# A change to a kernel

A Trainium2 kernel in raw Bass. Each change is traced through the code before it is run; then its result is given, and at the end why.

## The inputs

From the reference program:

~~~python
D_MODEL = 2048
BATCH = 1
SEQ = 256
DEPTH = 1
MIX_WIDTH = D_MODEL
RWKV_WIDTH = MIX_WIDTH // 2
RWKV_HEAD_DIM = 64
RWKV_HEADS = RWKV_WIDTH // RWKV_HEAD_DIM
DECAY_LORA = max(32, int(round(1.8 * RWKV_WIDTH ** 0.5 / 32)) * 32)
AAA_LORA = max(32, int(round(1.8 * RWKV_WIDTH ** 0.5 / 32)) * 32)
GATE_LORA = max(32, int(round(0.6 * RWKV_WIDTH ** 0.8 / 32)) * 32)
RWKV_COLS = 3 * RWKV_WIDTH + DECAY_LORA + AAA_LORA + GATE_LORA
DIFF_WIDTH = MIX_WIDTH - RWKV_WIDTH
DIFF_HEAD_DIM = 64
DIFF_V_DIM = 2 * DIFF_HEAD_DIM
DIFF_HEADS = DIFF_WIDTH // DIFF_V_DIM
DIFF_COLS = 3 * DIFF_WIDTH
IN_COLS = RWKV_COLS + DIFF_COLS
D_FF = 4 * D_MODEL
ROPE_THETA = 10000.0
Q_BLOCK = 128
LN_EPS = 1e-5
RWKV_GN_EPS = 64e-5
SUBLN_EPS = 1e-5
DEEPNORM_ALPHA = (2 * DEPTH) ** 0.25
DEEPNORM_BETA = (8 * DEPTH) ** -0.25
kernel_name = "hymba_rwkv7_diffattn_deepnorm"
~~~

The reference program's inputs, by name, type and shape:

~~~text
x: float32 [1, 256, 2048]
positions: int32 [1, 256]
w_in: float32 [1, 2048, 6432]
mu_shift: float32 [1, 3360]
rwkv_w0: float32 [1, 1024]
rwkv_w_up: float32 [1, 64, 1024]
rwkv_a0: float32 [1, 1024]
rwkv_a_up: float32 [1, 64, 1024]
rwkv_g_up: float32 [1, 160, 1024]
rwkv_k_k: float32 [1, 1024]
rwkv_k_a: float32 [1, 1024]
rwkv_r_k: float32 [1, 16, 64]
rwkv_gn_gain: float32 [1, 1024]
rwkv_gn_bias: float32 [1, 1024]
diff_lambda_q1: float32 [1, 64]
diff_lambda_k1: float32 [1, 64]
diff_lambda_q2: float32 [1, 64]
diff_lambda_k2: float32 [1, 64]
diff_subln_gain: float32 [1, 128]
w_out: float32 [1, 2048, 2048]
ln1_gain: float32 [1, 2048]
ln1_bias: float32 [1, 2048]
w_ff1: float32 [1, 2048, 8192]
w_ff2: float32 [1, 8192, 2048]
ln2_gain: float32 [1, 2048]
ln2_bias: float32 [1, 2048]
~~~

## The kernel

This version passes the check below. Parts that the changes do not touch are left out, as marked.

~~~python
import math
from contextlib import ExitStack
import numpy as np
import concourse.bass as bass
from concourse import mybir
ALU = mybir.AluOpType
ACT = mybir.ActivationFunctionType
F32 = mybir.dt.float32
F32R = mybir.dt.float32r
I32 = mybir.dt.int32
AX_X = mybir.AxisListType.X
P = 128
# ... lines 13 to 18 left out
NB = RW // P
DH = 8
KT = D // P
C = 64
NC = S // C
# ... lines 24 to 30 left out
UNITS = 32
# ... lines 32 to 50 left out
C_CSU, C_CIU, C_CID = 4 * P, 4 * P + C, 4 * P + 2 * C
# ... lines 52 to 60 left out
    same = p // C == q // C
# ... lines 62 to 84 left out
        at = C_SEL + b * P
# ... lines 86 to 89 left out
def build(nc, t):
    ctx = ExitStack()
    with ctx:
        BASE, SL_BYTES = 16512, 8192
        SMALL = BASE + 25 * SL_BYTES
        def at(name, slot, shape, dtype=F32, byte=0):
            return nc.alloc_sbuf_tensor_at(name, shape, dtype, offset=BASE + slot * SL_BYTES + byte)
        def small(name, col, shape, dtype=F32):
            return nc.alloc_sbuf_tensor_at(name, shape, dtype, offset=SMALL + 4 * col)
        def sem(name):
            return ctx.enter_context(nc.semaphore(name))
# ... lines 101 to 108 left out
        aup = at("aup", 12, [P, RW], byte=4096)
        sig = at("sig", 13, [P, TT_, RW])
        kr = at("kr", 14, [P, NB, TT_, 2, P])
        e2 = at("e2", 16, [P, NB, S])
        bt = at("bt", 17, [P, NB, S])
        krv = at("krv", 18, [P, 3 * NB, S])
        ki = at("ki", 21, [P, NB, S])
        qk = at("qk", 22, [P, 2 * DH, S])
        xstage = at("xstage", 22, [P, KT, S])
        vd = at("vd", 24, [P, TT_, RW])
        cosb = at("cosb", 24, [P, S])
        sinb = at("sinb", 24, [P, S], byte=1024)
        angt = [at(f"angt{i}", 24, [P, S], byte=2048 + 1024 * i) for i in range(3)]
        posi = at("posi", 24, [P, S], I32, byte=5120)
        rot = at("rot", 12, [P, 2, S])
        sqt = at("sqt", 13, [P, 2, S])
        inv = at("inv", 13, [P, 2, S], byte=2048)
        rkt_ = at("rkt_", 13, [P, 2, S], byte=4096)
        yt = at("yt", 13, [P, NB, S])
        oshi = [at("oshi0", 16, [P, NB, S], F32R), at("oshi1", 14, [P, NB, S], F32R)]
        oslo = [at("oslo0", 17, [P, NB, S], F32R), at("oslo1", 15, [P, NB, S], F32R)]
        gate_s = at("gate_s", 8, [P, NB, S])
        amask = at("amask", 12, [P, 3 * P], byte=2048)
        lamv = at("lamv", 12, [P, 4, HD], byte=3584)
        lamt = at("lamt", 12, [P, 2, HD], byte=4608)
        sm = at("sm", 13, [P, 2, 3 * P])
        pr = at("pr", 13, [P, 2, 3 * P], byte=3072)
        att = at("att", 13, [P, 3 * P], byte=6144)
        attT = [at(f"attT{h}", 16, [P, 3 * P], byte=1536 * h) for h in range(5)]
        attT += [at(f"attT{h}", 12, [P, 3 * P], byte=5120 + 1536 * (h - 5)) for h in (5, 6)]
        attT += [at("attT7", 22, [P, 3 * P])]
        otok = at("otok", 23, [P, TT_, RW])
        osq = [at(f"osq{a}", 22, [P, 4, P], byte=2048 + 2048 * a) for a in range(TT_)]
        osum = small("osum", 888, [P, TT_, DH])
        levc = at("levc", 13, [P, N_LEV, C], byte=6144)
        ATs = [at("AT01", 24, [P, UNITS // 2, C], byte=2048), at("AT23", 13, [P, UNITS // 2, C])]
# ... lines 145 to 150 stand in the diff
        ktm = at("ktm", 24, [P, NB, TT_, P])
        z1 = at("z1", 22, [P, NB, TT_, P])
        um = at("um", 23, [P, NB, TT_, P])
        kttm = at("kttm", 11, [P, NB, TT_, P])
        pm = at("pm", 20, [P, UNITS, C])
        mt = [None, at("mt1", 11, [P, NB, C]), at("mt2", 11, [P, NB, C], byte=2048)]
        st = [None] + [at(f"st{c}", 8, [P, NB, C], byte=2048 * (c - 1)) for c in range(1, NC)]
        rbt = at("rbt", 12, [P, UNITS, C])
        rkt = at("rkt", 13, [P, UNITS, C])
        sel16 = at("sel16", 21, [2 * NB, NB, P])
        ginv = at("ginv", 21, [2 * NB, S], byte=4096)
        sumg = at("sumg", 21, [P, 32], byte=5120)
        yf = at("yf", 20, [P, NB, S])
        gup = at("gup", 10, [P, 2, RW])
        gsq = at("gsq", 24, [P, NB, S])
        xres = at("xres", 22, [P, TT_, D])
        x1f = at("x1f", 16, [P, KT, S])
        whi_end, wlo_end = at("whi_end", 10, [P, SLAB], F32R), at("wlo_end", 11, [P, SLAB], F32R)
        gain1 = at("gain1", 12, [P, D])
        bias1 = at("bias1", 13, [P, D])
        hid = at("hid", 14, [P, DFF // P, S])
        gain2 = at("gain2", 8, [P, D])
        bias2 = at("bias2", 9, [P, D])
        cst = small("cst", 0, [P, C_SMALL])
        lncol = small("lncol", C_SMALL, [P, 2, KT])
        vec = small("vec", 768, [P, V_ALL])
        wt = small("wt", 888, [65, S])
        wa = small("wa", 888 + 256, [P, S])
        sg = [small(f"sg{i}", 888 + 512 + 256 * i, [P, S]) for i in range(2)]
        hs = small("hs", 888, [P, 2, S])
        shi = [at(f"shi{i}", 24, [P, 2, S], F32R, byte=2048 * i) for i in range(2)]
        slo = [at(f"slo{i}", 24, [P, 2, S], F32R, byte=4096 + 2048 * i) for i in range(2)]
# ... lines 183 to 185 left out
        sums = small("sums", 1960, [P, 2, 4])
# ... lines 187 to 190 left out
        ps = ctx.enter_context(nc.psum_tensor("ps", [P, 8, 512], F32))
        s_stage = [sem(f"stage_loaded{i}") for i in range(NST)]
        s_hi, s_lo, s_used = sem("hi_ready"), sem("lo_ready"), sem("slab_used")
        s_free, s_mix = sem("acc_free"), sem("mix_scaled")
        s_x = [sem(f"x_loaded{i}") for i in range(4)]
        s_xhi, s_xlo = sem("act_hi_ready"), sem("act_lo_ready")
        s_cst, s_pos, s_attc, s_levc, s_gup = (
            sem("consts_loaded"), sem("positions_loaded"), sem("attention_consts_loaded"),
            sem("level_masks_loaded"), sem("gate_up_loaded"))
        s_ln1c, s_ln2c, s_xres, s_out = (
            sem("ln1_vectors_loaded"), sem("ln2_vectors_loaded"), sem("x_reloaded"), sem("output_stored"))
        s_vecl, s_lncol = sem("vectors_loaded"), sem("ln1_columns_loaded")
        s_vec, s_lup = sem("vectors_ready"), sem("lora_weights_loaded")
        s_lora, s_z, s_sig = sem("lora_activated"), sem("decay_logits"), sem("decay_sigmoid")
        s_item, s_itemd, s_gam = sem("rate_or_cumsum"), sem("rate_or_cumsum_done"), sem("chunk_decay_kept")
        s_ang, s_sin, s_tab = sem("angle_step"), sem("sines_ready"), sem("rotary_tables_ready")
        s_rotc, s_rotm, s_rotd = sem("rot_copied"), sem("rot_multiplied"), sem("rotary_done")
        s_sq, s_ss, s_nrm = sem("kk_squares"), sem("kk_sums"), sem("kk_norms")
        s_ew = sem("elementwise_step")
        s_rk, s_bon, s_kk, s_pl = sem("bonus_terms"), sem("bonus_sums"), sem("kk_ready"), sem("pool_step")
        s_bonv = sem("bonus_ready")
        s_vdc = sem("v_copied")
        s_lamd = sem("lambda_step")
        s_lame = sem("lambda_exps")
        s_sc, s_smd, s_exp, s_at, s_atc, s_o, s_oc = (
            sem("scores_ready"), sem("masked_scores_ready"), sem("probs_ready"), sem("attention_transposed"),
            sem("attention_T_copied"), sem("four_heads_out"), sem("four_heads_copied"))
        s_attn, s_attd = sem("attention_ready"), sem("attention_step")
        s_osum, s_osd, s_orc, s_on, s_ot = (
            sem("head_square_sums"), sem("head_roots"), sem("head_inverses"), sem("heads_normalised"),
            sem("heads_turned"))
        s_ohi, s_olo = [sem("diff_hi_ready"), sem("rwkv_hi_ready")], [sem("diff_lo_ready"), sem("rwkv_lo_ready")]
# ... lines 223 to 228 stand in the diff
        s_trd = sem("transposed_copied_vector")
        s_pp, s_pc, s_up, s_uc = sem("p_products"), sem("p_copied"), sem("u_products"), sem("u_ready")
        s_mt, s_mtd, s_rp, s_rd = sem("step_products"), sem("step_ready"), sem("read_products"), sem("read_ready")
        s_w, s_ms, s_st, s_yp = sem("state_inputs"), sem("state_products"), sem("state_ready"), sem("y_first_products")
        s_y, s_yc = sem("y_products"), sem("y_copied")
        s_sumg, s_sel16, s_ginv, s_bc = (
            sem("norm_windows_loaded"), sem("norm_rows_loaded"), sem("gn_inverses"), sem("gn_spread"))
        s_gs = sem("gate_copied")
        s_mean, s_cen, s_gsq, s_var, s_sd, s_gn, s_gate, s_yg = (
            sem("gn_means"), sem("gn_centred"), sem("gn_squares"), sem("gn_vars"), sem("gn_roots"),
            sem("gn_step"), sem("gate_ready"), sem("rwkv_out_ready"))
        s_ahi, s_alo = sem("moving_hi_ready"), sem("moving_lo_ready")
        s_row, s_ln, s_std, s_rs, s_nrmq, s_nrmd, s_gq, s_lnd, s_lnp, s_lnk = (
            sem("row_sums_ready"), sem("ln_moments"), sem("ln_roots"), sem("ln_scales"), sem("ln_normalised"), sem("ln_normalised_vector"),
            sem("ln_gained"), sem("ln_done_vector"), sem("ln_done_pool"), sem("ln_chain"))
        s_pg = sem("ln_gained_pool")
        s_xt, s_x1h, s_x1f, s_x1l = sem("x1_transposed"), sem("x1_hi"), sem("x1_scaled"), sem("x1_lo")
        s_x1v = sem("x1_lo_vector")
        s_plow, s_psum = sem("projection_low_copied"), sem("projection_summed")
        s_low, s_sum, s_ff = sem("low_half_copied"), sem("hidden_summed"), sem("hidden_ready")
        block = ctx.enter_context(nc.Block())
        def col(v, n=0):
            return vec[:, v + n:v + n + 1]
        def vcol(v, blk):
            return vec[:, bass.ds(blk + v, 1)]
        def over(ap, n):
            return ap.unsqueeze(1).broadcast_to([ap.shape[0], n, ap.shape[1]])
        def f(ap):
            return ap.bitcast(F32)
        SU, IU, ID = cst[:, C_SU:C_SU + P], cst[:, C_IU:C_IU + P], cst[:, C_ID:C_ID + P]
        BD = cst[:, C_BD:C_BD + P]
        CSU, CIU, CID = (cst[:, o:o + C] for o in (C_CSU, C_CIU, C_CID))
        M1, M1T = levc[:, 0, :], levc[:, 6, :]
        def mask(ap):
            return ap.bitcast(I32)
        def banks(a, n=2, lo=0, hi=512):
            return ps[:, a:a + n, lo:hi]
        def unit(b, hp, a):
            return (b // 2) * 8 + hp * 4 + (b % 2) * 2 + a
        def chunk_rows(c):
            return slice(C * c, C * c + C)
        def chunk_cols(a, c):
            return slice(P * a + C * c, P * a + C * c + C)
        STREAM = ((0, 2), (1, 3))
        FIRST_SLAB = (1, 8)
        def solve_at(q):
            for turn, q0 in enumerate(FIRST_SLAB):
                if q == q0:
                    return turn, 0
# ... lines 278 to 283 stand in the diff
        LAST_PAIR = DFF // P - 2
        def out_bank(a, q):
            return (6, 4, 2, 0)[q] + a
        TURN_BANK = (0, 2, 0, 2, 0, 0, 0, 4)
        READ_BANK = (2, 4, 4, 2)
        HEAD_BANK = (2, 3, 6, 7)
        WIDE = range(G_OUT + 11, G_FF1 + 2)
        def buf(g):
            return g % (4 if g in WIDE else NHL)
        def ff1_bank(k):
            return 2 - 2 * k
        def at_group(s):
            return ATs[s // 2][:, 8 * (s % 2):8 * (s % 2) + 8, :]
        def group(x, s):
            return x[:, 8 * s:8 * s + 8, :]
        def hr(hp):
            return slice(HD * hp, HD * hp + HD)
        def quarter(q):
            return slice(512 * q, 512 * q + 512)
        def tok(a):
            return slice(P * a, P * a + P)
        @block.sync
        def _(sp):
            def slab(n, k, src):
                if not (isinstance(n, int) and n < NST):
                    sp.wait_ge(s_lo, n - (NST - 1))
                sp.dma_start(stage[k % NST][:, :], src).then_inc(s_stage[k % NST], 16)
            def slabs(base, first, last, src):
                with sp.Fori(first, last) as i:
                    for k in range(4):
                        slab(i * 4 + (base + k), base + k, src[bass.ds(i * 4 + k, 1), :, :])
# ... lines 315 to 336 left out
            def eyes(n):
                half = slice(16 * n, 16 * n + 16)
                sp.wait_ge(s_pl, 8 * n + 8)
                for dst in (ATs[n][:, :, :], TM[:, half, :], TT[:, half, :]):
# ... lines 341 to 379 left out
        def _(pe):
            def mm(out, lhsT, rhs, start=True, stop=True):
                return pe.matmul(out, lhsT, rhs, start=start, stop=stop, skip_group_check=True)
# ... lines 383 to 385 left out
            def both(bank, w, cols, k):
                mm(ps[:, bank, :], whi[w][:, cols], acts[:, k, :, :].rearrange("p h q -> p (h q)"), start=(k == 0),
                   stop=False)
                return mm(ps[:, bank, 0:S], wlo[w][:, cols], acthi[:, k, :], start=False, stop=(k == KT - 1))
            def pairs(b0, g, k0):
                for s in range(2):
                    halves_ready(g + s)
                    for j in range(8):
                        for fb in range(2):
                            last = both(b0 + fb, (k0 + s) % NHL, slice(256 * j + fb * P, 256 * j + fb * P + P), 8 * s + j)
                    last.then_inc(s_used, 1)
            def chunk(b0, g, k0, width=256, slabs=2, ready=None):
                kts = SLAB // width
                for s in range(slabs):
                    w = (k0 + s) % NHL
                    halves_ready(g + s)
                    for j in range(kts):
# ... lines 403 to 405 left out
                        for fb in range(width // P):
                            acc = ps[:, b0 + fb, 0:S]
# ... lines 408 to 412 left out
            def rows(g, k0, n, h, first, last_, each=False):
# ... lines 414 to 418 left out
                for a, q, kk in order:
                    acc = ps[:, 4 * a + 2 - 2 * h + q, :]
                    cols = slice(HALF * kk + 512 * q, HALF * kk + 512 * q + 512)
                    mm(acc, shi[b][:, kk, tok(a)], whi[w][:, cols], start=(first and kk == 0), stop=False)
# ... lines 423 to 436 left out
            for n in range(2 * NB):
                b, bk = n % NB, 4 + n % 4
# ... lines 439 to 442 left out
                if n < NB:
                    mm(ps[:, bk, 0:S], aup[64:128, P * b:P * b + P], wa[64:128, :]).then_inc(s_item, 1)
                else:
                    for a in range(TT_):
                        last = mm(ps[:, bk, 256 * a:256 * a + 256], sig[:, a, P * b:P * b + P],
                                  cst[:, C_SU:C_SU + 2 * P])
                    last.then_inc(s_item, 1)
            for j in range(NB // 2):
                for c in range(3):
                    m = 3 * j + c
                    pe.wait_ge(s_free, m + 1)
                    pairs(2 * (m % 2), G_MIX + 2 * m, G_MIX + 2 * m)
                    if c == 1:
                        pe.wait_ge(s_sq, j + 1)
                        mm(ps[:, 4 + j % 2, :], BD, sqt[:, :, :]).then_inc(s_ss, 1)
                    if c == 2:
                        pe.wait_ge(s_rk, j + 1)
                        mm(ps[:, 6 + j % 2, :], BD, rkt_[:, :, :]).then_inc(s_bon, 1)
            def pairs_by_head(s, bk, left, right):
                for side, (lhs, rhs) in enumerate((left, right)):
                    for j in range(4):
                        b, a, o = 2 * s + j // 2, j % 2, 256 * side + C * j
                        for c in range(2):
                            for hp in range(2):
                                last = mm(ps[chunk_rows(c), bk + hp, o:o + C], lhs(hp, b, a, c), rhs(hp, b, a, c))
                return last
            def tb(hp, b, a, c):
                return bt[hr(hp), b, chunk_cols(a, c)]
            def tki(hp, b, a, c):
                return ki[hr(hp), b, chunk_cols(a, c)]
            def tk(hp, b, a, c):
# ... lines 474 to 485 stand in the diff
                if lev == 0:
                    if turn == 0:
                        pe.wait_ge((s_nrm, s_bonv)[st], NB // 2)
                    else:
                        pe.wait_ge(s_upd[st], 5)
                    pe.wait_ge(s_pl, 4 * s + 4)
                    last = pairs_by_head(s, bk, (tk, tb), (tb, tk))
                else:
                    if lev == 1:
# ... lines 495 to 513 stand in the diff
                if s == 0:
                    pe.wait_ge(s_free, m + 1)
                halves_ready(g)
                work = solve_at(q)
                for j in range(8):
                    if work and j in (1, 3):
                        level_x(j // 2, *work)
                    if work and work[1] and j in (5, 7):
                        level_t(j // 2 - 2, *work)
                    k = 8 * s + j
                    for fb in range(2):
                        last = both(2 * (m % 2) + fb, g % NHL, slice(256 * j + fb * P, 256 * j + fb * P + P), k)
                last.then_inc(s_used, 1)
            def scores(h):
                pe.wait_ge(s_rotd, DH // 2 + h // 2 + 1)
                if h == 0:
                    pe.wait_ge(s_upd[1], 10)
                else:
                    pe.wait_ge(s_smd, h)
                for a in range(TT_):
                    for c in range(2):
                        o = (0, P)[a]
                        last = mm(ps[:, 6 + c, o:o + P * (a + 1)], qk[hr(c), h, tok(a)],
                                  qk[hr(c), DH + h, 0:P * (a + 1)])
                last.then_inc(s_sc, 1)
            def turn_weights(h):
                pe.wait_ge(s_attn, h + 1)
                if h >= 2:
                    pe.wait_ge(s_atc, h - 1)
                else:
                    pe.wait_ge(s_upd[0], 10)
                for j in range(3):
# ... lines 546 to 582 left out
            def turned(i, bk):
                for k in range(2):
                    for b2 in range(2):
                        for a in range(TT_):
                            o = P * (2 * b2 + a)
                            last = pe.transpose(ps[:, bk + k, o:o + P],
# ... lines 589 to 593 left out
            def read_out(s, bk):
                pairs_by_head(s, bk, (tb, tr), (tki, tr)).then_inc(s_rdx, 1)
# ... lines 596 to 653 left out
            def kb(G):
                for b2 in range(4):
                    for a in range(TT_):
                        for c in range(2):
                            for hp in range(2):
                                o, b = C * (2 * b2 + a), 4 * G + b2
                                last = mm(ps[chunk_rows(c), 4 * G + hp, o:o + C], tki(hp, b, a, c), tk(hp, b, a, c))
                last.then_inc(s_kb, 1)
            def value_terms(G):
                pe.wait_ge(s_kbm, G + 1)
                for c0 in range(2):
                    for j in range(8):
                        for c, bank in ((c0, 0), (1 - c0, 1)):
                            b, a, hp = 4 * G + 2 * bank + j // 4, j // 2 % 2, j % 2
                            rows_ = chunk_rows(c)
                            last = mm(ps[rows_, 4 * G + bank, C * j:C * j + C], kbt[rows_, unit(b, hp, a), :],
                                      vtm[rows_, b, a, hr(hp)])
                last.then_inc(s_z1p, 1)
            def p_products(g):
                for c0 in range(2):
                    for j in range(8):
                        u, rows_ = 8 * g + j, chunk_rows((c0 + j) % 2)
                        b, hp, a = 2 * g + j // 2 % 2, j // 4, j % 2
                        last = mm(ps[rows_, 2 + g % 2, C * j:C * j + C], TT[rows_, u, :], kttm[rows_, b, a, hr(hp)])
                last.then_inc(s_pp, 1)
            def u_products(g):
                bank = 4 * (g // 2) + g % 2
                pe.wait_ge(s_z1, g + 1)
                for c0 in range(2):
                    for j in range(8):
                        b, a, hp, rows_ = 2 * g + j // 4, j // 2 % 2, j % 2, chunk_rows((c0 + j) % 2)
                        last = mm(ps[rows_, bank, C * j:C * j + C], TT[rows_, unit(b, hp, a), :], z1[rows_, b, a, hr(hp)])
                last.then_inc(s_up, 1)
            def transitions():
                last = {}
                for b in range(NB):
                    for hp in range(2):
                        for c, bank in ((1, 2), (2, 3)):
                            a, rows_ = c // 2, chunk_rows(c % 2)
                            last[c] = mm(ps[hr(hp), bank, C * b:C * b + C], pm[rows_, unit(b, hp, a), :],
                                         btm[rows_, b, a, hr(hp)])
                for c in (1, 2):
                    last[c].then_inc(s_mt, 1)
            def read_terms(*chunks):
                last = {}
                for b in range(NB):
                    for hp in range(2):
                        for c in chunks:
                            a, rows_ = c // 2, chunk_rows(c % 2)
                            last[c] = mm(ps[hr(hp), (4, 5, 2)[c - 1], C * b:C * b + C], pm[rows_, unit(b, hp, a), :],
                                         rbt[rows_, unit(b, hp, a), :])
# ... lines 705 to 707 left out
            def state_inputs(*chunks):
                last = {}
                for b in range(NB):
                    for c in chunks:
                        for hp in range(2):
                            a, rows_ = c // 2, chunk_rows(c % 2)
                            o = ps[hr(hp), STATE_BANK[c], C * b:C * b + C]
                            mm(o, ktm[rows_, b, a, hr(hp)], vtm[rows_, b, a, hr(hp)], start=(b == 0), stop=False)
                    for c in chunks:
                        for hp in range(2):
                            a, rows_ = c // 2, chunk_rows(c % 2)
                            o = ps[hr(hp), STATE_BANK[c], C * b:C * b + C]
                            last[c] = mm(o, btm[rows_, b, a, hr(hp)], um[rows_, b, a, hr(hp)], start=False, stop=(c == 0))
                for c in chunks:
                    last[c].then_inc(s_w, 1)
            def state_step(c):
# ... lines 724 to 726 left out
                for b in range(NB):
                    for hp in range(2):
                        last = mm(ps[hr(hp), STATE_BANK[c], C * b:C * b + C], mt[c][hr(hp), b, :], st[c][hr(hp), b, :],
# ... lines 730 to 766 left out
            def read_inputs(g):
                for b, a, o in spots(g):
                    u0 = unit(b, 0, a)
                    for hp in range(2):
                        for cc in range(2):
                            rows_, out = chunk_rows(cc), ps[hr(hp), (4, 2)[g // 2] + cc, o:o + C]
                            mm(out, vtm[rows_, b, a, hr(hp)], rkt[rows_, u0 + 4 * hp, :],
                               start=(g % 2 == 0 and b == 2 * g and a == 0), stop=False)
                    for hp in range(2):
                        for cc in range(2):
                            rows_, out = chunk_rows(cc), ps[hr(hp), (4, 2)[g // 2] + cc, o:o + C]
                            last = mm(out, um[rows_, b, a, hr(hp)], rbt[rows_, u0 + 4 * hp, :], start=False,
                                      stop=(a == 0 and cc == 0))
                last.then_inc(s_yp, 1)
            def read_state(g, c):
                a, cc = divmod(c, 2)
                for b2 in range(2):
                    b, o = 2 * g + b2, 256 * (g % 2) + C * (2 * b2 + a)
                    for hp in range(2):
                        last = mm(ps[hr(hp), (4, 2)[g // 2] + cc, o:o + C], st[c][hr(hp), b, :],
# ... lines 787 to 869 left out
            def turn(a, G):
# ... lines 871 to 877 left out
            def both_of_tile(bank, w, cols, k, a):
                out = ps[:, bank, :].rearrange("p (h q) -> p h q", h=2)[:, :, tok(a)]
                mm(out, whi[w][:, cols], acts[:, k, :, tok(a)], start=(k == 0), stop=False)
                return mm(ps[:, bank, tok(a)], wlo[w][:, cols], acthi[:, k, tok(a)], start=False, stop=(k == KT - 1))
            def first_unit(a, G):
# ... lines 883 to 888 left out
                for k in range(4 * G, 4 * G + 4):
                    for fb in range(2):
                        c0 = 256 * (k % 8) + fb * P
                        last = both_of_tile(ff1_bank(0) + fb, buf(g), slice(c0, c0 + P), k, a)
# ... lines 893 to 898 left out
            for G in range(4):
                turn(0, G)
# ... lines 901 to 903 left out
            for G in range(4):
                turn(1, G)
# ... lines 906 to 948 left out
        def _(act):
            def A(out, in_, func, **kw):
                return act.activation(out, in_, func, **kw)
            def hi(g, k0):
# ... lines 953 to 955 left out
                A(whi[k0 % NHL][:, :], stage[k0 % NST][:, :], ACT.Copy).then_inc(s_hi, 1)
            def hi_wide(g):
# ... lines 958 to 960 left out
                A(whi[buf(g)][:, :], stage[g % NST][:, :], ACT.Copy).then_inc(s_hi, 1)
            def split(src, g, n, h):
                act.wait_ge(s_used, g - 1)
                A(shi[h][:, :, :], src, ACT.Copy).then_inc(s_ahi, 1)
            def x_hi(j):
                act.wait_ge(s_x[j], 16)
                A(acthi[:, 4 * j:4 * j + 4, :], xstage[:, 4 * j:4 * j + 4, :], ACT.Copy).then_inc(s_xhi, 1)
# ... lines 968 to 975 left out
            A(wa[:, :], ps[:, 0, 0:S], ACT.Copy, scale=col(V_OMMU, 24))
            A(sg[0][:, :], ps[:, 1, 0:S], ACT.Copy, scale=col(V_OMMU, 25)).then_inc(s_mix, 1)
# ... lines 978 to 981 left out
            A(sg[1][:, :], ps[:, 2, 0:S], ACT.Copy, scale=col(V_OMMU, 26)).then_inc(s_mix, 1)
# ... lines 983 to 988 left out
            for n in range(2 * NB):
                b, bk = n % NB, 4 + n % 4
# ... lines 991 to 993 left out
                if n < NB:
                    A(bt[:, b, :], ps[:, bk, 0:S], ACT.Sigmoid, bias=col(V_A0, b)).then_inc(s_itemd, 1)
                else:
                    A(kr[:, b, :, :, :].rearrange("p a e q -> p (a e q)"), ps[:, bk, :], ACT.Exp, scale=-DECAY)
                    A(e2[:, b, :].rearrange("p (a q) -> p a q", a=TT_),
                      ps[:, bk, :].rearrange("p (a e q) -> p a e q", a=TT_, e=2)[:, :, 1, :],
# ... lines 1000 to 1003 left out
            def low_copied(m):
                act.wait_ge(s_used, G_MIX + 2 * m + 2)
                act.wait_ge(s_free, m + 2)
                A(hs[:, :, :], banks(2 * (m % 2), 2, S, 2 * S), ACT.Copy).then_inc(s_plow, 1)
            for j in range(NB // 2):
                for c in range(3):
                    m = 3 * j + c
                    g = G_MIX + 2 * m
                    hi(g + 2, g + 2)
                    if c == 1:
                        act.wait_ge(s_free, m + 2)
                        for b in (2 * j, 2 * j + 1):
                            last = A(sqt[:, b % 2, :], krv[:, b, :], ACT.Square, scale=col(V_KK, b))
                        last.then_inc(s_sq, 1)
                    if c == 2:
                        act.wait_ge(s_ss, j + 1)
                        A(inv[:, :, :].rearrange("p b q -> p (b q)"), ps[:, 4 + j % 2, :], ACT.Sqrt).then_inc(s_nrm, 1)
                    low_copied(m)
                    hi(g + 3, g + 3)
                    act.wait_ge(s_psum, m + 1)
                    for fb in range(2):
                        blk = NB * c + 2 * j + fb
                        last = A(krv[:, blk, :], hs[:, fb, :], ACT.Copy, scale=col(V_OMMU, blk))
                    last.then_inc(s_mix, 1)
            def rot_copied(n):
                act.wait_ge(s_psum, N_RKV + n + 1)
                if n:
                    act.wait_ge(s_rotd, n)
                for j in range(4):
                    o, s = 32 * j, 32 * (j ^ 1)
                    last = A(rot[o:o + 32, :, :], hs[s:s + 32, :, :], ACT.Copy)
                last.then_inc(s_rotc, 1)
            def level_done(st, turn, lev):
                s, bk = STREAM[st][turn], 4 + 2 * st
                act.wait_ge(s_ptx[st], 5 * turn + lev)
                if lev < 5:
                    A(group(TM, s).rearrange("p u q -> p (u q)"), ps[:, bk, :], ACT.Copy)
                    A(group(TT, s).rearrange("p u q -> p (u q)"), ps[:, bk + 1, :], ACT.Copy).then_inc(s_upd[st], 1)
                else:
                    A(group(TT, s).rearrange("p (k u) q -> p k (u q)", k=2), banks(bk, 2, 0, 256), ACT.Copy
                      ).then_inc(s_upd[st], 1)
            for q in range(1, 2 * N_QK):
                if q % 2 == 0:
                    low_copied(N_RKV + q // 2 - 1)
                hi(G_QK + q + 1, G_QK + q + 1)
                if q % 2 == 0:
                    rot_copied(q // 2 - 1)
                work = solve_at(q)
                if work and work[1]:
                    level_done(0, *work)
                    level_done(1, *work)
            low_copied(N_MIX - 1)
            hi(G_VD + 1, G_VD + 1)
            rot_copied(N_QK - 1)
            def probs(h):
                act.wait_ge(s_smd, h + 1)
                if h:
                    act.wait_ge(s_attn, h)
                for c in range(2):
                    for a in range(TT_):
                        o = (0, P)[a]
                        last = A(pr[:, c, o:o + P * (a + 1)], sm[:, c, o:o + P * (a + 1)], ACT.Exp,
                                 scale=HD ** -0.5, bias=nmx[:, 0, 2 * c + a:2 * c + a + 1],
                                 accum_out=sums[:, 0, 2 * c + a:2 * c + a + 1])
                last.then_inc(s_exp, 1)
            def weights_turned(h):
                act.wait_ge(s_at, h + 1)
                A(attT[h][:, :], ps[:, turn_bank(h), 0:3 * P], ACT.Copy).then_inc(s_atc, 1)
            def values_mixed(i):
                act.wait_ge(s_o, i + 1)
                for a in range(TT_):
                    A(otok[:, a, 512 * i:512 * i + 512], ps[:, 6 + a, :], ACT.Copy)
                    last = A(osq[a][:, :, :].rearrange("p h q -> p (h q)"), ps[:, 6 + a, :], ACT.Square)
# ... lines 1077 to 1081 left out
            def heads_hi(p):
                act.wait_ge(s_ot, p + 1)
                A(oshi[0][:, 2 * p:2 * p + 2, :].rearrange("p h q -> p (h q)"), ps[:, HEAD_BANK[p], :], ACT.Copy,
                  scale=col(V_G08)).then_inc(s_ohi[0], 1)
            def values_copied(m):
                act.wait_ge(s_used, G_VD + 4 * m + 4)
                act.wait_ge(s_rotd, N_QK)
                for a in range(TT_):
                    A(vd[:, a, 512 * m:512 * m + 512], ps[:, 2 * m + a, :], ACT.Copy).then_inc(s_vdc, 1)
# ... lines 1091 to 1102 left out
            def turned(i):
                act.wait_ge(s_tr, 2 * i + 1)
                A((kttm, vtm, btm, ktm)[i // 2][:, 4 * (i % 2):4 * (i % 2) + 2, :, :].rearrange("p b a q -> p (b a q)"),
                  ps[:, TURN_BANK[i], :], ACT.Copy).then_inc(s_trc, 1)
# ... lines 1107 to 1125 left out
            def p_copied(g):
                act.wait_ge(s_pp, g + 1)
                A(pm[:, 8 * g:8 * g + 8, :].rearrange("p u q -> p (u q)"), ps[:, 2 + g % 2, :], ACT.Copy
# ... lines 1129 to 1131 left out
            for g in range(4):
                if g % 2 == 0:
                    act.wait_ge(s_z1p, g // 2 + 1)
                A(z1[:, 2 * g:2 * g + 2, :, :].rearrange("p b a q -> p (b a q)"), ps[:, 4 * (g // 2) + g % 2, :],
                  ACT.Copy).then_inc(s_z1, 1)
# ... lines 1137 to 1139 left out
            for g in range(4):
                act.wait_ge(s_up, g + 1)
                A(um[:, 2 * g:2 * g + 2, :, :].rearrange("p b a q -> p (b a q)"), ps[:, 4 * (g // 2) + g % 2, :],
                  ACT.Copy).then_inc(s_uc, 1)
            def copied(g):
                act.wait_ge(s_y, 2 * (g // 2) + 2)
                A(yf[:, 2 * g:2 * g + 2, :].rearrange("p b (a c q) -> p c (b a) q", a=TT_, c=2),
                  banks((4, 2)[g // 2], 2, 256 * (g % 2), 256 * (g % 2) + 256).rearrange("p c (u q) -> p c u q", q=C),
                  ACT.Copy).then_inc(s_yc, 1)
# ... lines 1149 to 1151 left out
            def gate_copied(g):
                act.wait_ge(s_gate, g + 1)
                A(gate_s[:, 2 * g:2 * g + 2, :].rearrange("p b q -> p (b q)"), ps[:, 2, :], ACT.Copy).then_inc(s_gs, 1)
            def rwkv_hi(g):
                act.wait_ge(s_yg, g + 1)
                A(oshi[1][:, 2 * g:2 * g + 2, :], yt[:, 2 * g:2 * g + 2, :], ACT.Copy).then_inc(s_ohi[1], 1)
# ... lines 1158 to 1188 left out
            def x1_hi(a, G):
                act.wait_ge(s_x1f, 16 * a + 4 * G + 4)
                ks = slice(4 * G, 4 * G + 4)
                A(acthi[:, ks, tok(a)], x1f[:, ks, tok(a)], ACT.Copy).then_inc(s_x1h, 1)
# ... lines 1193 to 1201 left out
            def ff1(i, k, last=False):
                k0, b0 = G_FF1 + 2 * k, ff1_bank(k)
# ... lines 1204 to 1208 left out
                A(hid[:, bass.ds(i * 4 + 2 * k, 2), :], ps[:, b0:b0 + 2, S:2 * S], ACT.Copy).then_inc(s_low, 1)
# ... lines 1210 to 1214 left out
            for k in range(2):
                if k == 1:
                    act.wait_ge(s_ff, 1)
                    A(shi[0][:, :, :], hid[:, 0:2, :], ACT.Copy).then_inc(s_ahi, 1)
# ... lines 1219 to 1230 left out
            for n in range(LAST_PAIR - 2, LAST_PAIR + 2):
                g = G_FF2 + n
                if n == LAST_PAIR + 1:
                    act.wait_ge(s_stage[g % NST], 16 * (g // NST + 1))
                    A(whi_end[:, :], stage[g % NST][:, :], ACT.Copy).then_inc(s_hi, 1)
# ... lines 1236 to 1249 left out
        def _(dve):
# ... lines 1251 to 1323 left out
            def halves_added(m):
                dve.wait_ge(s_plow, m + 1)
                TTn(hs[:, :, :], banks(2 * (m % 2), 2, 0, S), hs[:, :, :], ALU.add).then_inc(s_psum, 1)
# ... lines 1327 to 1344 left out
                        dve.wait_ge(s_free, m + 2)
                        for b in (2 * j, 2 * j + 1):
                            last = STT(rkt_[:, b % 2, :], krv[:, NB + b, :], col(V_RK, b), ki[:, b, :], ALU.mult, ALU.mult)
                        last.then_inc(s_rk, 1)
                        rt = kr[:, two, :, 1, :]
                        TTn(rt, rt, R.rearrange("p b (a q) -> p b a q", a=TT_), ALU.mult)
                    lo(g + 2, g + 2)
                    if c == 2:
                        dve.wait_ge(s_nrm, j + 1)
                        TS(inv[:, :, :], inv[:, :, :], 1e-12, None, ALU.max).then_inc(s_ew, 1)
                        dve.wait_ge(s_ew, E + 3)
                        dve.reciprocal(inv[:, 0, :], inv[:, 0, :]).then_inc(s_ew, 1)
                    halves_added(m)
                    lo(g + 3, g + 3)
                    dve.wait_ge(s_mix, m + 3)
                    for fb in range(2):
                        blk = NB * c + 2 * j + fb
                        out = krv[:, blk, 1:S]
                        last = STT(out, hs[:, fb, 0:S - 1], col(V_MU, blk), out, ALU.mult, ALU.add)
                    last.then_inc(s_free, 1)
            bonus_and_kk(NB // 2 - 1)
            def over8(ap):
                return ap.unsqueeze(1).unsqueeze(1).broadcast_to([P, 2, 4, C])
            def by_head(x):
                return x.rearrange("p (h u) q -> p h u q", h=2)
            def sides(bk):
                return (banks(bk, 2, o, o + 256).rearrange("p h (u q) -> p h u q", q=C) for o in (0, 256))
            def level_x(st, turn, lev):
                s, bk = STREAM[st][turn], 4 + 2 * st
                ab, bb = sides(bk)
                dve.wait_ge(s_px[st], 6 * turn + lev + 1)
# ... lines 1376 to 1386 stand in the diff
            def rotary(n):
                dve.wait_ge(s_rotc, n + 1)
                out = qk[:, 2 * n:2 * n + 2, :]
                TTn(out, hs[:, :, :], over(cosb[:, :], 2), ALU.mult).then_inc(s_free, 1)
                TTn(rot[:, :, :], rot[:, :, :], over(sinb[:, :], 2), ALU.mult).then_inc(s_rotm, 1)
                dve.wait_ge(s_rotm, n + 1)
                dve.wait_ge(s_free, 2 + N_RKV + n + 1)
                TTn(out, out, rot[:, :, :], ALU.add).then_inc(s_rotd, 1)
            dve.wait_ge(s_levc, 16)
            for q in range(1, 2 * N_QK):
                work = solve_at(q)
                if q % 2 == 0:
                    halves_added(N_RKV + q // 2 - 1)
                if work and work[1]:
                    level_x(0, *work)
                lo(G_QK + q + 1, G_QK + q + 1)
                if work and not work[1]:
                    level_x(0, *work)
                if work:
                    level_x(1, *work)
                if q % 2 == 0:
                    rotary(q // 2 - 1)
            halves_added(N_MIX - 1)
            lo(G_VD + 1, G_VD + 1)
            rotary(N_QK - 1)
            dve.wait_ge(s_attc, 80)
            for j in range(2):
                dve.tensor_tensor_reduce(lamt[:, j, :], lamv[:, 2 * j, :], lamv[:, 2 * j + 1, :], 1.0, 0.0,
                                         ALU.mult, ALU.add, lam[:, j:j + 1]).then_inc(s_lamd, 1)
            ad = 0
            def att_link(ins):
# ... lines 1418 to 1466 left out
            def read_out(s):
                ab, bb = sides(READ_BANK[s])
                dve.wait_ge(s_rdx, s + 1)
                TTn(by_head(group(rbt, s)), ab, over8(CIU), ALU.mult)
                TTn(by_head(group(rkt, s)), bb, over8(CIU), ALU.mult).then_inc(s_rdm, 1)
# ... lines 1472 to 1509 left out
            for G in range(2):
                dve.wait_ge(s_kb, G + 1)
                for hp in range(2):
                    last = TTn(kbt[:, 16 * G:16 * G + 16, :].rearrange("p (b h u) q -> p h b u q", b=2, h=2)[:, hp],
                               ps[:, 4 * G + hp, :].rearrange("p (b u q) -> p b u q", b=2, q=C),
                               over8(CSU), ALU.mult)
# ... lines 1516 to 1524 left out
            for c in range(1, NC):
                dve.wait_ge(s_rp, c)
                rt = kr[:, :, c // 2, 1, chunk_rows(c % 2)]
                TTn(rt, rt, ps[:, (4, 5, 2)[c - 1], :].rearrange("p (b q) -> p b q", b=NB), ALU.add).then_inc(s_rd, 1)
            for c in range(NC - 1):
# ... lines 1530 to 1533 left out
                TTn(st[c + 1][:, :, :], ps[:, (3, 0, 1)[c], :].rearrange("p (b q) -> p b q", b=NB),
# ... lines 1535 to 1641 left out
            def ff1(i, k, last=False):
                k0 = G_FF1 + 2 * k
                b0 = ff1_bank(k)
# ... lines 1645 to 1652 left out
                TTn(h2, ps[:, b0:b0 + 2, 0:S], h2, ALU.add).then_inc(s_sum, 1)
# ... lines 1654 to 1712 left out
        def _(pool):
            PT = pool.tensor_tensor
            with pool.Fori(0, NB // 2) as j:
                def pair(x):
                    return x[:, bass.ds(j * 2, 2), :]
                kk, bb, kb_, e = pair(krv), pair(bt), pair(ki), pair(e2)
                kt = kr[:, bass.ds(j * 2, 2), :, 0, :]
                pool.wait_ge(s_kk, j + 1)
                PT(bb, bb, kk, ALU.mult).then_inc(s_pl, 1)
                PT(kt, kt, kk.rearrange("p b (a q) -> p b a q", a=TT_), ALU.mult).then_inc(s_pl, 1)
                pool.wait_ge(s_pl, j * 4 + 2)
                PT(bb, bb, e, ALU.mult).then_inc(s_pl, 1)
# ... lines 1725 to 1743 left out
def layout(inputs):
    a = {k: np.asarray(v) for k, v in inputs.items()}
    w_in = a["w_in"][0]
    def cut(w, c0, width, slabs):
        piece = w[:, c0:c0 + width].reshape(slabs, KT // slabs, P, width)
# ... lines 1749 to 1768 left out
        np.full((P, 1), LN_EPS, np.float32)], axis=1)
# ... lines 1770 to 1779 left out
    out = {
# ... lines 1781 to 1783 left out
        "w_ff2": sweeps(a["w_ff2"][0]), "vecs": vecs, "eyes": np.tile(np.eye(C, dtype=np.float32), (2, UNITS)), "ln1_cols": ln1_cols, "consts": shape_constants(),
# ... lines 1785 to 1800 left out
~~~

## The check

Each version is built for the chip and then run in the instruction-level simulator with its race detector on. The run must end, and the outputs must be finite and agree with the reference within bounds. A version can fail by a data race, a semaphore race, a deadlock, NaN or inf, wrong values, a read of memory that it has not written, or a refusal by the build. The simulator fills memory that was never written with NaN and refuses most reads of bytes that still belong to an earlier tile.

## Change 1, to the kernel above

~~~diff
--- before.py
+++ after.py
@@ -145,6 +145,7 @@
         TM = at("TM", 16, [P, UNITS, C])
         TT = at("TT", 18, [P, UNITS, C])
         XM = [at("XM0", 24, [P, 8, C], byte=6144), at("XM1", 12, [P, 8, C], byte=5120)]
+        AF = [at(f"AF{i}", 12, [P, 2, C], byte=7168 + 512 * i) for i in range(2)]
         kbt = at("kbt", 8, [P, UNITS, C])
         vtm = at("vtm", 9, [P, NB, TT_, P])
         btm = at("btm", 10, [P, NB, TT_, P])
@@ -223,6 +224,7 @@
         s_init = [sem("eyes_loaded_first_groups"), sem("eyes_loaded_second_groups")]
         s_px, s_xm, s_ptx, s_upd = ([sem(f"{name}_stream{i}") for i in range(2)] for name in (
             "level_x", "level_x_masked", "level_products", "level_done"))
+        s_ax = sem("level_factors_ready")
         s_rdx, s_rdm = sem("read_out_products"), sem("read_out_masked")
         s_tr, s_trc = sem("transposed"), sem("transposed_copied")
         s_kb, s_kbm, s_z1p, s_z1 = sem("kb_products"), sem("kb_masked"), sem("z1_products"), sem("z1_ready")
@@ -278,6 +280,10 @@
                 if q0 + 2 <= q < q0 + 7:
                     return turn, q - q0 - 1
             return None
+        def side_a(j, c, lev):
+            return c ^ (lev - 1) % 2 if j == 3 else c
+        def side_s(j, c, lev):
+            return 1 - c if j < 2 else side_a(j, c, lev)
         def turn_bank(h):
             return 4 + h % 2
         HALF = D // 2
@@ -474,12 +480,43 @@
                 return kr[hr(hp), b, a, 0, chunk_rows(c)]
             def tr(hp, b, a, c):
                 return kr[hr(hp), b, a, 1, chunk_rows(c)]
-            def halves_of(bk, a0, b0):
-                for c0 in range(2):
-                    for j in range(4):
-                        for c, jj, bank in ((c0, j, bk), (1 - c0, 4 + j, bk + 1)):
-                            rows_ = chunk_rows(c)
-                            last = mm(ps[chunk_rows(1 - c), bank, C * j:C * j + C], a0[rows_, jj, :], b0[rows_, jj, :])
+            SQUARES = [((ho, jo, 0), (1 - ho, 2 + jo, 0), (ho, jo, 1), (1 - ho, 2 + jo, 1)) for jo in range(2) for ho in range(2)]
+            def x_products(st, s, bk, lev):
+                a0, b0 = at_group(s), group(TM, s)
+                for square in SQUARES:
+                    for h, j, c in square:
+                        u, rows_ = 4 * h + j, chunk_rows(side_a(j, c, lev))
+                        left = a0[rows_, u, :] if side_a(j, c, lev) == c else AF[st][rows_, h, :]
+                        last = mm(ps[chunk_rows(side_s(j, c, lev)), bk + h, C * j:C * j + C], left, b0[rows_, u, :])
+                return last
+            def last_products(st, s, bk):
+                xm, tt = XM[st], group(TT, s)
+                for square in SQUARES:
+                    for h, j, c in square:
+                        u, rows_ = 4 * h + j, chunk_rows(side_s(j, c, 5))
+                        last = mm(ps[chunk_rows(c), bk + h, C * j:C * j + C], xm[rows_, u, :], tt[rows_, u, :])
+                return last
+            def t_products(st, s, bk, lev):
+                xm, tt = XM[st], group(TT, s)
+                def inverse(h, j, r):
+                    u, rows_ = 4 * h + j, chunk_rows(r)
+                    c = r ^ side_s(j, 0, lev)
+                    return mm(ps[chunk_rows(side_a(j, c, lev + 1)), bk, C * u:C * u + C], tt[rows_, u, :], xm[rows_, u, :])
+                def transposed(h, j, r):
+                    u, rows_ = 4 * h + j, chunk_rows(r)
+                    c = r ^ side_s(j, 0, lev)
+                    return mm(ps[chunk_rows(side_s(j, c, lev + 1)), bk + 1, C * u:C * u + C], xm[rows_, u, :], tt[rows_, u, :])
+                for h in range(2):
+                    for j in range(2):
+                        inverse(h, j, 0)
+                        inverse(h, j, 1)
+                        transposed(h, j, 0)
+                        last = transposed(h, j, 1)
+                    for first, second in ((inverse, transposed), (transposed, inverse)):
+                        first(h, 2, 0)
+                        second(h, 2, 1)
+                        first(h, 3, 0)
+                        last = second(h, 3, 1)
                 return last
             def level_x(st, turn, lev):
                 s, bk = STREAM[st][turn], 4 + 2 * st
@@ -495,19 +532,12 @@
                         pe.wait_ge(s_xm[st], 6 * turn + 1)
                     else:
                         pe.wait_ge(s_upd[st], 5 * turn + lev - 1)
-                    last = halves_of(bk, at_group(s), group(TM, s))
+                    last = x_products(st, s, bk, lev)
                 last.then_inc(s_px[st], 1)
             def level_t(st, turn, lev):
                 s, bk = STREAM[st][turn], 4 + 2 * st
-                xm, tt = XM[st], group(TT, s)
                 pe.wait_ge(s_xm[st], 6 * turn + lev + 1)
-                if lev == 5:
-                    last = halves_of(bk, xm, tt)
-                else:
-                    for j in range(8):
-                        for r, out, bank, a0, b0 in ((0, 1, 0, tt, xm), (1, 0, 0, tt, xm), (0, 0, 1, xm, tt), (1, 1, 1, xm, tt)):
-                            rows_ = chunk_rows(r)
-                            last = mm(ps[chunk_rows(out), bk + bank, C * j:C * j + C], a0[rows_, j, :], b0[rows_, j, :])
+                last = last_products(st, s, bk) if lev == 5 else t_products(st, s, bk, lev)
                 last.then_inc(s_ptx[st], 1)
             for q in range(2 * N_QK):
                 m, g, s = N_RKV + q // 2, G_QK + q, q % 2
@@ -1376,11 +1406,17 @@
                 if lev == 0:
                     if st == 0:
                         dve.wait_ge(s_init[turn], 48)
-                    dve.copy_predicated(by_head(at_group(s)), mask(over8(CSU)), bb)
+                    tt = by_head(group(TT, s))
+                    dve.copy_predicated(by_head(at_group(s)), mask(over8(CSU)), bb).then_inc(s_ax, 1)
                     dve.copy_predicated(by_head(group(TM, s)), mask(over8(M1)), ab)
+                    dve.copy_predicated(tt[:, :, 2:4], mask(over8(M1T)[:, :, 2:4]), bb[:, :, 2:4])
                     for c in range(2):
                         rows_, out = chunk_rows(c), chunk_rows(1 - c)
-                        last = dve.copy_predicated(by_head(group(TT, s))[out], mask(over8(M1T)[out]), bb[rows_])
+                        dve.copy_predicated(tt[out, :, 0:2], mask(over8(M1T)[out, :, 0:2]), bb[rows_, :, 0:2])
+                    dve.wait_ge(s_ax, 2 * turn + st + 1)
+                    for c in range(2):
+                        rows_, out = chunk_rows(c), chunk_rows(1 - c)
+                        last = dve.tensor_copy(AF[st][out, :, :], by_head(at_group(s))[rows_, :, 3, :])
                     last.then_inc(s_xm[st], 1)
                 else:
                     TTn(by_head(XM[st]), ab, over8(levc[:, lev, :]), ALU.mult).then_inc(s_xm[st], 1)
~~~

### Trace

1. The hunks, in the diff's order.
 - Allocation: `AF0`/`AF1`, [P, 2, 64] fp32, slot 12, bytes 7168 and 7680.
 - Semaphore `s_ax`.
 - Helpers `side_a(j, c, lev)` and `side_s(j, c, lev)`.
 - TensorE: `halves_of` gives way to `x_products`, `last_products` and `t_products`, on PSUM banks `bk`, `bk+1` with `bk = 4 + 2*st`.
 - TensorE: `level_x` and `level_t` call them, with their waits kept.
 - VectorE, level 0: `TT` is written in different halves for j < 2 and j ≥ 2, `AF` is filled, and `s_ax` is counted.

2. Space for `AF`. Each is 2*64*4 = 512 bytes, so they cover 7168–7680 and 7680–8192 of an 8192-byte slot. `XM1` at 5120 is 8*64*4 = 2048 bytes and ends at 7168, and `lamt` ends at 5120. The overlaps are `aup` (4096–8192), `attT6` (6656–8192) and `rbt`. `aup` is last read by the rate matmuls, earlier in the TensorE queue than the level-0 products whose `s_px` VectorE awaits. `attT6` follows `scores(0)`, which has `pe.wait_ge(s_upd[1], 10)`, and `turn_weights(0)`, which waits on `s_upd[0]` at 10. Both come after the last `AF` read. `rbt` follows `s_rdx`, later still. The space closes.

3. `s_ax`. VectorE increments it once per level-0 call, in the order (turn 0, st 0), (0, 1), (1, 0), (1, 1). The waits `2 * turn + st + 1` are 1, 2, 3, 4. Each increment precedes its own wait on one queue, with no other setter. That wait also covers the same-engine read of `at_group` that the Trainium skill's VectorE page says the DRAIN does not make safe. It closes.

4. Who fills `AF`, and in which half? `tensor_copy(AF[st][out], by_head(at_group(s))[rows_, :, 3, :])` has [64, 2, 64] on each side and puts chunk c of u = 3 on half 1-c. One input starting on another partition than the output is no two-input quadrant case. `s_xm` is incremented by the last copy on a strict FIFO engine, and TensorE waits `s_xm >= 6*turn+1` before level 1. A turn-1 refill follows `s_px` of that turn, which TensorE posts after the turn-0 reads. It closes.

5. Does the layout stay consistent? For j = 3, `c ^ (lev - 1) % 2` parses as c ^ ((lev-1) % 2): lev 1 gives c, lev 2 gives 1-c, lev 5 gives c. At level 2, chunk 0 of j = 3 has `TM` on half 1, and `AF` supplies the left operand there. At level 1, `TT` is on 1-c for j < 2 and on c for j = 2, 3, matching the split `copy_predicated` lines.

6. In `t_products`, c = r ^ side_s(j, 0, lev) recovers the chunk. The inverse lands at `side_a(lev+1)` and the transpose at `side_s(lev+1)`, as the next x level reads them. At level 5, j = 3: `side_s` = c, and `last_products` writes rows c for every unit, which later `TT` readers expect. Columns C*j in bank `bk+h` and C*u in `bk`/`bk+1` match `sides` and `level_done`. Values are consistent, and each product has start=True with no accumulation to lose.

7. Does reordering disturb PSUM against other engines? `s_xm` orders VectorE's bank read before `t_products`; `s_upd` orders ScalarE's read before the next x level. Both waits remain. It closes.

8. Is TensorE ordered against itself in one bank? These matmuls have 64 input rows and 64 output rows, so each occupies a row tile r and a column half o, written r→o. The old x products were always r→1-r, so half 1 of either bank was written only from row tile 0. The old t products wrote bank `bk` as r→1-r and `bk+1` as r→r. Within each old group, a bank half had one row tile as its writer.

9. New x products, level 1, first square (ho = 0, jo = 0):
 - (0,0,0): 0→1, bank bk
 - (1,2,0): 0→0, bank bk+1
 - (0,0,1): 1→0, bank bk
 - (1,2,1): 1→1, bank bk+1
 The four use distinct bank halves. The second square (ho = 1, jo = 0) starts with (1,0,0): 0→1, bank bk+1. The matmul just before it wrote 1→1, bank bk+1. Both write partitions 64–127 of bank bk+1, at columns 128–191 and 0–63, from different row tiles, with no wait between.

10. Does reuse of a PE tile order that pair? Tile (0→1) was last used by the first matmul of the previous square, so its reuse waits for that one, not for the fourth, which was issued directly before. The Trainium skill's TensorE page says different row groups run concurrently, starting about 4 ns apart. In-order start and completion does not stop the overlap.

11. A middle trip, square 2 to 3 (ho 1 to 0, jo 0 to 1): the last is (0,2,1), 1→1 in bank bk, then (0,1,0), 0→1 in bank bk. The pattern repeats. Square 3 to 4 repeats it in bank bk+1. Level 5's `last_products` has the same alternation: j < 2 goes 1-c→c and j ≥ 2 goes c→c.

12. `t_products` for one h, after j = 0, 1. The first round is 0→0 bk, 1→1 bk+1, 0→1 bk, 1→0 bk+1. The second starts with transposed(h,2,0), 0→0 in bank bk+1. Its predecessor transposed(h,3,1) wrote 1→0 in bank bk+1. This is the same unordered pair on partitions 0–63. The entry to j = 2 is milder: 0→0 in bk follows 1→0 in bk by three, with a reuse of tile (0→0) between them.

13. The Trainium skill's PSUM page says different row tiles may not access one bank at the same time, that software must synchronise them, and that a collision raises an error or damages sums. Column disjointness does not help, because a collision is per bank × quadrant.

14. Weighing. Layout, semaphores, `AF` lifetime and operand legality all close. The remaining fault is the adjacent writes of steps 9 to 12, met first in the first level-1 `x_products`. The squares are arranged to keep four tiles apart, and the doubt is whether the detector treats queue order at a square's edge as enough. The forecast is a PSUM bank conflict between two TensorE writes.

Verdict before the run: it fails with a data race (chance of passing: 36 in 100).

### Result

The version failed with a data race.

~~~text
PsumBankConflict: PSUM bank conflict (core 0): PE WRITE(ps) and the earlier PE WRITE(ps) both use PSUM bank 5, partitions 64-95, and nothing orders them: the earlier instruction is PE instruction #1116 and engine PE is only synchronized with PE instructions through #1076. PSUM collision: two Tensor Engine matmuls from different row tiles (stationary operands at SBUF partitions 64 and 0, tiling mode 64x64) write the same PSUM bank quadrant (partitions 64-127 and 64-127) without ordering. The PE array runs different row tiles of one tiling mode concurrently; on trn2 this is NRT error 1004 (PSUM_COLLISION) at 4 or more fp32 columns per matmul and silently wrong sums at 1-2 columns.
Prior Instruction I-1889 :  PE Matmult out=[dt.float32@ps_set+264832:[[4096, 64], [1, 64]]] in=[dt.float32@TM_110_set+131456:[[2048, 64], [1, 64]], dt.float32@AT01_108_set+65920:[[1024, 64], [1, 64]]] start_tensor_calc=True stop_tensor_calc=True tile_size=(64, 64) tile_position=(64, 64) 
Current Instruction I-1890 :  PE Matmult out=[dt.float32@ps_set+264704:[[4096, 64], [1, 64]]] in=[dt.float32@TM_110_set+256:[[2048, 64], [1, 64]], dt.float32@AT01_108_set+256:[[1024, 64], [1, 64]]] start_tensor_calc=True stop_tensor_calc=True tile_size=(64, 64) tile_position=(0, 64) 
~~~

## Trying a fix

Step 9 found it: I-1889 is product (1,2,1), tile (64, 64), and I-1890 is (1,0,0), tile (0, 64), both in bank 5; steps 11 and 12 name its repeats. One row tile per bank half is needed: crossing products in `bk`, straight ones in `bk + 1`.

~~~diff
--- before.py
+++ after.py
@@ -482,29 +482,42 @@
                 return kr[hr(hp), b, a, 1, chunk_rows(c)]
             SQUARES = [((ho, jo, 0), (1 - ho, 2 + jo, 0), (ho, jo, 1), (1 - ho, 2 + jo, 1)) for jo in range(2) for ho in range(2)]
+            def inv_slot(h, j, lev):
+                return (1, 4 * h + 3) if j == 2 and lev > 1 else (0, 4 * h + j)
+            def tr_slot(h, j, lev):
+                return (0, 4 * h + 2) if j == 3 and lev > 1 else (1, 4 * h + j)
+            def kept(s, slot, rows_):
+                return group((TM, TT)[slot[0]], s)[rows_, slot[1], :]
             def x_products(st, s, bk, lev):
-                a0, b0 = at_group(s), group(TM, s)
+                a0 = at_group(s)
                 for square in SQUARES:
                     for h, j, c in square:
                         u, rows_ = 4 * h + j, chunk_rows(side_a(j, c, lev))
                         left = a0[rows_, u, :] if side_a(j, c, lev) == c else AF[st][rows_, h, :]
-                        last = mm(ps[chunk_rows(side_s(j, c, lev)), bk + h, C * j:C * j + C], left, b0[rows_, u, :])
+                        o = C * (2 * h + j % 2)
+                        last = mm(ps[chunk_rows(side_s(j, c, lev)), bk + j // 2, o:o + C], left,
+                                  kept(s, inv_slot(h, j, lev), rows_))
                 return last
             def last_products(st, s, bk):
-                xm, tt = XM[st], group(TT, s)
+                xm = XM[st]
                 for square in SQUARES:
                     for h, j, c in square:
-                        u, rows_ = 4 * h + j, chunk_rows(side_s(j, c, 5))
-                        last = mm(ps[chunk_rows(c), bk + h, C * j:C * j + C], xm[rows_, u, :], tt[rows_, u, :])
+                        v, rows_ = 2 * h + j % 2, chunk_rows(side_s(j, c, 5))
+                        last = mm(ps[chunk_rows(c), bk + j // 2, C * v:C * v + C], xm[rows_, 4 * (j // 2) + v, :],
+                                  kept(s, tr_slot(h, j, 5), rows_))
                 return last
             def t_products(st, s, bk, lev):
-                xm, tt = XM[st], group(TT, s)
+                xm = XM[st]
                 def inverse(h, j, r):
-                    u, rows_ = 4 * h + j, chunk_rows(r)
+                    v, rows_ = 4 * (j // 2) + 2 * h + j % 2, chunk_rows(r)
                     c = r ^ side_s(j, 0, lev)
-                    return mm(ps[chunk_rows(side_a(j, c, lev + 1)), bk, C * u:C * u + C], tt[rows_, u, :], xm[rows_, u, :])
+                    k, u = inv_slot(h, j, lev + 1)
+                    return mm(ps[chunk_rows(side_a(j, c, lev + 1)), bk + k, C * u:C * u + C],
+                              kept(s, tr_slot(h, j, lev), rows_), xm[rows_, v, :])
                 def transposed(h, j, r):
-                    u, rows_ = 4 * h + j, chunk_rows(r)
+                    v, rows_ = 4 * (j // 2) + 2 * h + j % 2, chunk_rows(r)
                     c = r ^ side_s(j, 0, lev)
-                    return mm(ps[chunk_rows(side_s(j, c, lev + 1)), bk + 1, C * u:C * u + C], xm[rows_, u, :], tt[rows_, u, :])
+                    k, u = tr_slot(h, j, lev + 1)
+                    return mm(ps[chunk_rows(side_s(j, c, lev + 1)), bk + k, C * u:C * u + C],
+                              xm[rows_, v, :], kept(s, tr_slot(h, j, lev), rows_))
                 for h in range(2):
                     for j in range(2):
@@ -1071,5 +1084,6 @@
                     A(group(TT, s).rearrange("p u q -> p (u q)"), ps[:, bk + 1, :], ACT.Copy).then_inc(s_upd[st], 1)
                 else:
-                    A(group(TT, s).rearrange("p (k u) q -> p k (u q)", k=2), banks(bk, 2, 0, 256), ACT.Copy
+                    A(group(TT, s).rearrange("p (h k u) q -> p k h (u q)", h=2, k=2),
+                      banks(bk, 2, 0, 256).rearrange("p k (h x) -> p k h x", h=2), ACT.Copy
                       ).then_inc(s_upd[st], 1)
             for q in range(1, 2 * N_QK):
~~~

From level 1 on, each half of `bk` has the opposite row tile as its only writer, and each half of `bk + 1` its own. The new risk is unit numbering: `XM` takes PSUM order, inverse j = 2 sits in `TT`, transpose j = 3 in `TM`, and the level-5 copy restores the order. The existing waits cover both tensors. Wrong values or a refused access pattern remain possible, though less likely than a pass. Chance of passing: 85 in 100.

The patched version passed the check.

The pass confirms that keeping one row tile per bank half in these groups cures the fault, steps 11 and 12 included; the new unit numbering was tested only together with it, and not on a chip. No wait is added and the four-tile squares stay. "One row tile per bank half is needed" is too strict: two row tiles may write one half with a wait between them. Level 0 sends row tile 0 to both halves of `bk`; the wait on `s_xm` orders level 1 after it, and the wait on `s_upd[st]` at 5 orders turn 1's level 0 after turn 0's level 5.

## Why change 1 failed

Step 13 names the rule: different row tiles may not write one bank quadrant concurrently. Before the change each bank half had one row tile per group, and the waits on `s_xm` and `s_upd` stood between groups. The message gives error 1004 on trn2 at 4 or more columns; here there are 64, so the same fault is to be expected on a chip (not run there).

The trace in hindsight. The forecast was right, by the true cause, and step 9 decided it. Step 6 is false at "as the next x level reads them": `x_products` reads `TM`, `at_group` and `AF`, and the transposed result in `TT` is read only by the next `t_products` or by `last_products`. Step 2 is false at "The overlaps are `aup`", `attT6` and `rbt`: `gain1`, [P, D], 8192 bytes in slot 12, overlaps too, and its load is not among the printed lines. Step 10's "its reuse waits for that one" was a guess; the message credits order only through #1076. Step 12's "milder" rests on the same guess: at the entry to j = 2, too, two row tiles write one half of `bk` with no wait between them. The result settles step 14's doubt: queue order at a square's edge is not enough. The conflicts in steps 11 and 12 were not reached in the failing run.

To carry over. When matmuls on different row tiles are regrouped, list for every PSUM bank and 32-partition quadrant which row tile writes it, across group edges as well as inside a group; two row tiles without a wait between them can collide even at disjoint columns.
